# A change to a kernel

A Trainium2 kernel in raw Bass. Each change is traced through the code before it is run; then its result is given, and at the end why.

## The inputs

From the reference program:

~~~python
D_MODEL = 1024
BATCH = 1
SEQ = 256
DEPTH = 1
N_META = 16
NORM_EPS = 1e-6
HG_HEADS = 8
HG_DK = D_MODEL // HG_HEADS
HG_DV = D_MODEL // HG_HEADS
HG_WIDTH = HG_HEADS * HG_DK
HG_CHUNK = 16
MLA_HEADS = 8
QK_NOPE = 128
QK_ROPE = 64
V_HEAD = 128
Q_LORA = 256
KV_LORA = 256
ROPE_THETA = 10000.0
ATTN_BLOCK = 128
FFN_HIDDEN = ((8 * D_MODEL + 3 * 256 - 1) // (3 * 256)) * 256
IN_SIZES = (HG_WIDTH, HG_WIDTH, HG_WIDTH, HG_WIDTH,
            Q_LORA, KV_LORA, QK_ROPE,
            D_MODEL, D_MODEL)
IN_COLS = sum(IN_SIZES)
DEPTH_2 = 2
D_MIX = D_MODEL
D_CONV = D_MIX // 2
CONV_WIDTH = 31
N_HEADS = 8
HEAD_DIM = 64
D_ATTN = N_HEADS * HEAD_DIM
N_IDX_HEADS = 8
IDX_DIM = 64
TOPK_MAX = 256
Q_BLOCK = 64
POS_BLOCK = 128
LN_EPS = 1e-5
IDX_SCALE = IDX_DIM ** -0.5
IDX_W_SCALE = N_IDX_HEADS ** -0.5
DEEPNORM_ALPHA = (2.0 * DEPTH_2) ** 0.25
DEEPNORM_BETA = (8.0 * DEPTH_2) ** -0.25
D_IN = sum(IN_SIZES_2)
_drawn_inputs = setup_inputs
def setup_inputs(seed=0):
    out = dict(first_inputs(seed))
    for name, value in second_inputs(seed + 1).items():
        if name != "x":
            out[name + "_2"] = value
    return out
def setup_inputs(seed=0):
    import zlib
    import numpy as np
    out = dict(_drawn_inputs(seed))
    spreads = {}
    factors = {'b_gate': 6.228,
     'lb_logits': 2.87,
     'q_a_norm_g': 4.014,
     'kv_a_norm_g': 3.595,
     'ffn_post_g': 2.691,
     'conv_b_2': 8.0,
     'conv_ln_g_2': 8.0,
     'conv_ln_b_2': 8.0,
     'post_ln_g_2': 3.706,
     'post_ln_b_2': 4.009}
    for name, (base, spread) in spreads.items():
        noise = np.random.default_rng([zlib.crc32(name.encode()), seed]).standard_normal(out[name].shape)
        drawn = base * np.exp(spread * noise) if base else spread * noise
        out[name] = __import__('jax').numpy.asarray(drawn.astype(out[name].dtype))
    for name, factor in factors.items():
        out[name] = (out[name] * factor).astype(out[name].dtype)
    return out
~~~

## The kernel

This version passes the check below. Parts that the changes do not touch are left out, as marked.

~~~python
from contextlib import ExitStack
import numpy as np
import concourse.bass as bass
from concourse import mybir
F32 = mybir.dt.float32
F32R = mybir.dt.float32r
U32 = mybir.dt.uint32
ALU = mybir.AluOpType
ACT = mybir.ActivationFunctionType
P = 128
META = 16
SEQ = 256
L = META + SEQ
D = 1024
DC = D // P
HEADS = 8
EPS_RMS = 1e-6
EPS_LN = 1e-5
NEG = -3.0e38
BIG = 3.0e38
LORA = 256
NOPE, ROPE, VDIM = 128, 64, 128
MLA_SCALE = float(NOPE + ROPE) ** -0.5
FFN = 2816
FC = FFN // P
FFN_ITEMS = FFN // 256
LEVELS = 7
GATE_COL = 4 * D + 2 * LORA + ROPE
DEPTH2 = 2
CONV_C = 512
CC = CONV_C // P
TAPS = 31
HD = 64
TOPK = min(256, L // 4)
ROUNDS = -(-TOPK // 8)
IDX_SCALE = float(HD) ** -0.5
IDX_W_SCALE = float(HEADS) ** -0.5
ATT_SCALE = float(HD) ** -0.5
ALPHA = (2.0 * DEPTH2) ** 0.25
COL2 = dict(a=0, g=512, zc=1024, q=1536, k=2048, v=2560, za=3072, qi=3584, ki=4096)
KEY_CHUNKS = [(0, 128), (128, 128), (256, 16)]
CONST = {}
# ... lines 43 to 47 left out
N_CONST = _at
def shape_constants():
    c = np.zeros((P, N_CONST), np.float32)
    def put(name, a):
        at, n = CONST[name]
        c[:a.shape[0], at:at + n] = a
# ... lines 54 to 75 left out
VEC_LIST = [("mix_pre_g", 8), ("mix_post_g", 8), ("ffn_pre_g", 8), ("ffn_post_g", 8), ("b_gate", 16),
            ("lb_logits", 16), ("hg_norm_g", 1), ("q_a_norm_g", 2), ("kv_a_norm_g", 2),
            ("conv_b_2", 8), ("conv_ln_g_2", 8), ("conv_ln_b_2", 8), ("post_ln_g_2", 16), ("post_ln_b_2", 16)]
VEC = {}
# ... lines 80 to 83 left out
N_VEC = _at
TAP_COL = [N_VEC, N_VEC + TAPS * CC]
N_COLS = N_VEC + 2 * TAPS * CC
SLOTS = 3
ITEM_N = 2048
def items(name, n):
    return [(f"{name}{i}", 1) for i in range(n)]
STREAM = (items("c", 2) + [("kpe", 2)] + items("hg", 2) + items("wqb", 2) + items("wkvb", 2) + items("hg", 16)[2:]
# ... lines 92 to 97 left out
def pieces(item):
    if item.startswith("ffo"):
        return [(P, 0, 0, 6, P), (P, 6, 0, 5, P)]
    if item == "kpe":
        return [(2 * ROPE, 0, 0, DC, 2 * ROPE)]
    if item[2:] == "kw":
        return [(2 * HD + HEADS, 0, 0, DC, 2 * HD), (2 * HD + HEADS, 0, 2 * HD, DC, HEADS)]
    return [(2 * P, 0, 0, DC, P), (2 * P, 0, P, DC, P)]
PAIRS, PIECE_N = 4, DC * P
PIECES = [(n, m) for n, _ in STREAM if not n.startswith(("wqb", "wkvb")) for m in range(len(pieces(n)))]
SPLIT = {x: i for i, x in enumerate(PIECES)}
MLA_N = 2 * HEADS
DSA_N = [3 * HEADS, 2 * HEADS]
DSA_LAG = 2
CLN_STEP = [n - 4 for n in DSA_N]
def part(name, c):
    return f"{name}{c // 2}", c % 2
def ffi_chunk(j, up):
    return f"ffi{j // 2 * 2 + up}", j % 2
def z_chunks(l, s):
    n = DSA_N[l] + DSA_LAG + 1
    return [("zc" if z < 4 else "za", z % 4) for z in range(s * 8 // n, (s + 1) * 8 // n)]
ORDER = [("start", i) for i in range(12)]
# ... lines 121 to 138 left out
CHUNK = {c: i for i, c in enumerate(ORDER)}
SLOT, USE, PREV = {}, {}, {}
# ... lines 141 to 148 left out
ENDS = {g: SPLIT[x] for x, g in CHUNK.items() if x in SPLIT}
MLA_USED = dict(wqb0=("wqb", 9), wqb1=("wqb", 11), wkvb0=("wkvb", 12), wkvb1=("wkvb", 13))
def bass_blocks(nc, a, out):
    ctx = ExitStack()
    with ctx:
        def sb(name, shape, dt=F32):
            return ctx.enter_context(nc.sbuf_tensor(name, shape, dt))
        sems = {}
        def sem(name):
            if name not in sems:
                sems[name] = ctx.enter_context(nc.semaphore(name))
            return sems[name]
        ring = sb("ring", [P, SLOTS, ITEM_N])
        w_hi, w_lo = sb("w_hi", [P, PAIRS, PIECE_N], F32R), sb("w_lo", [P, PAIRS, PIECE_N], F32R)
        x_hi, x_lo = sb("x_hi", [P, DC, L], F32R), sb("x_lo", [P, DC, L], F32R)
        u_t = sb("u_t", [P, 4, L])
        const = sb("const", [P, N_CONST])
        MEANS = (D, LORA, P, CONV_C)
# ... lines 167 to 169 left out
        small = sb("small", [P, 64])
        hT = sb("hT", [P, DC, L])
        keep = sb("keep", [P, 2048])
        ZONE_A, ZONE_B = 10752, 13440
# ... lines 174 to 177 left out
        def in_zone(name, at, *shape):
            return nc.alloc_sbuf_tensor_at(name, [P, *shape], F32R, offset=zone_at + 4 * at)
        sq = sb("sq", [P, 2, L])
        nrm = sb("nrm", [P, 2, L])
        hg_rs = u_t[:, :, :].rearrange("p a b -> p (a b)")[:, 0:4 * SEQ].rearrange("p (a b) -> p a b", a=2)
        class Zone:
            def __init__(self, t, at=0):
                self.t, self.at = t, at
            def __call__(self, *shape):
                n = int(np.prod(shape))
                v = self.t[:, self.at:self.at + n]
                self.at += n
                if len(shape) == 2:
                    v = v.rearrange("p (a b) -> p a b", b=shape[1])
                if len(shape) == 3:
                    v = v.rearrange("p (a b c) -> p a b c", b=shape[1], c=shape[2])
                return v
        PS = ctx.enter_context(nc.psum_tensor("PS", [P, 8, 512], F32))
        def cst(name, rows=P):
            at, n = CONST[name]
            return const[0:rows, at:at + n]
        ident, rotm, cosT, sinT = cst("ident"), cst("rot"), cst("cos"), cst("sin")
        def vec(name, c):
            return cols[:, VEC[name] + c:VEC[name] + c + 1]
        eps_rms, eps_ln = small[:, 0:1], small[:, 1:2]
# ... lines 203 to 206 left out
        hg = z(HEADS, SEQ)
# ... lines 208 to 230 left out
        y_hg = Zone(zoneA, 3 * HEADS * L)(HEADS, SEQ)
        y_hi, y_lo = in_zone("y_hi", ZONE_A, DC, SEQ), in_zone("y_lo", ZONE_A + DC * SEQ, DC, SEQ)
# ... lines 233 to 248 left out
        szc, sza = z(CC, L), z(CC, L)
# ... lines 250 to 256 left out
        ycat = z(DC, L)
# ... lines 258 to 262 left out
        def slot(name):
            return ring[:, SLOT[name], :]
        def w_ready(eng, name):
            eng.wait_ge(sem(f"slot{SLOT[name]}_full"), USE[name])
        def piece_views(i):
            name, m = PIECES[i]
            width, row, col, rows, n = pieces(name)[m]
            src = slot(name)[:, row * width:(row + rows) * width].rearrange("p (k n) -> p k n", n=width)[:, :, col:col + n]
            return (src,) + tuple(w[:, i % PAIRS, 0:n * rows].rearrange("p (k n) -> p k n", n=n) for w in (w_hi, w_lo))
        def out_of_psum(eng, name, m=0):
            eng.wait_ge(sem("chunk_out"), CHUNK[name, m] + 1)
        def tap_weight(l, j, c):
            return cols[:, TAP_COL[l] + CC * j + c:TAP_COL[l] + CC * j + c + 1]
        Q_TILES = [(META, P, META + P), (META + P, P, L)]
        MLA_STEPS = [(h, *t) for h in range(HEADS) for t in Q_TILES]
        O_TILES = [[(0, META, META)] + Q_TILES, Q_TILES]
        TURN_BANKS = (6, 7, 2, 3)
        O_AT = {META: 0, META + P: 1, 0: 2}
        DSA_STEPS = [[(h, *t) for h in range(HEADS) for t in O_TILES[l]] for l in range(DEPTH2)]
        CAUSAL = {0: "causal_m", META: "causal_0", META + P: "causal_1"}
        block = ctx.enter_context(nc.Block())
        @block.sync
        def _(sp):
# ... lines 286 to 290 left out
            def free(name):
                before = PREV[name]
                if before in MLA_USED:
                    sp.wait_ge(sem("chunk_done"), CHUNK[MLA_USED[before]] + 1)
                elif before is not None:
                    sp.wait_ge(sem("w_lo"), SPLIT[before, len(pieces(before)) - 1] + 1)
            def full(name, ins):
                ins.then_inc(sem(f"slot{SLOT[name]}_full"), 16)
            def kview(w):
                return w.rearrange("(k p) n -> p k n", p=P)
            def load(name, w, n):
                k = w.shape[1]
                free(name)
                full(name, sp.dma_start(slot(name)[:, 0:k * n].rearrange("p (k n) -> p k n", k=k), w))
            w_in = kview(a["w_in"][0])
            def load_cols(name, w, count, c0=0, first=0):
                for i in range(first, count):
                    load(f"{name}{i}", w[:, :, c0 + i * 256:c0 + (i + 1) * 256], 256)
# ... lines 309 to 319 left out
            def load_twice(name, w, n, cols_):
                free(name)
                dst = slot(name)[:, 0:DC * (n + 64)].rearrange("p (k n) -> p k n", k=DC)
                full(name, sp.dma_start(dst[:, :, 0:64], w[:, :, cols_:cols_ + 64]))
                full(name, sp.dma_start(dst[:, :, 64:64 + n], w[:, :, cols_:cols_ + n]))
# ... lines 325 to 352 left out
        def _(pe):
            mm = nc.tensor.matmul
            def bank_free(g):
                if g >= 2:
                    pe.wait_ge(sem("chunk_out"), g - 1)
            def done(ins):
                ins.then_inc(sem("chunk_done"), 1)
            def linear(g, lhs, rhs, n, k=DC, rows=P, ready=None):
                bank_free(g)
                for i in range(k):
                    if ready:
                        ready(i)
                    last = mm(PS[0:rows, g % 2, 0:n], lhs(i), rhs(i), start=(i == 0), stop=(i == k - 1))
                done(last)
            def split_ready(i):
                pe.wait_ge(sem("w_lo"), i + 1)
            def three(out_, hi_w, lo_w, hi_x, lo_x, start, stop):
                mm(out_, hi_w, hi_x, start=start, stop=False)
                mm(out_, hi_w, lo_x, start=False, stop=False)
                return mm(out_, lo_w, hi_x, start=False, stop=stop)
            def chunk(name, m, x, t0=0, ready=None):
                g = CHUNK[name, m]
                split_ready(SPLIT[name, m])
# ... lines 376 to 385 left out
            def x_ready(tag):
                return lambda i: pe.wait_ge(sem(f"lo_{tag}"), i + 1)
            def mean_of(dim):
                return means[:, MEANS.index(dim), :]
            def norm_step(tag, c, count, bank, n, dim=D, first=0):
                pe.wait_ge(sem(f"sq_{tag}"), first + c + 1)
                mm(PS[:, bank, 0:n], mean_of(dim), sq[:, (first + c) % 2, 0:n], start=(c == 0),
                   stop=(c == count - 1)).then_inc(sem(f"sum_{tag}"), 1)
            def norm_sum(tag, count, bank, n, dim=D):
                for c in range(count):
                    norm_step(tag, c, count, bank, n, dim)
            def linear_norm(tag, chunks, n):
                for c, chunk in enumerate(chunks):
                    chunk()
                    if c:
                        norm_step(tag, c - 1, len(chunks), 2, n)
                norm_step(tag, len(chunks) - 1, len(chunks), 2, n)
            X = (x_hi, x_lo)
# ... lines 404 to 460 left out
            def rope(tag, i, src):
                if i >= 2:
                    pe.wait_ge(sem(f"{tag}_rope_out"), i - 1)
                mm(PS[:, 6 + i % 2, 0:src.shape[1]], rotm, src, start=True, stop=True)\
                    .then_inc(sem(f"{tag}_rope"), 1)
# ... lines 466 to 468 left out
            def attention_step(i, tag, steps, s_mm, o_mm, p_buf, pt_buf, probs, lag, o_banks):
                n = len(steps)
                if i < n:
                    if i >= 2:
                        pe.wait_ge(sem(f"{tag}_masked"), i - 1)
                    s_mm(steps[i], PS[:, 2 + i % 2, :]).then_inc(sem(f"{tag}_scores"), 1)
                j = i - lag
                if 0 <= j < n:
                    h, q0, nq, nk = steps[j]
                    pe.wait_ge(sem(f"{tag}_{probs}"), j + 1)
                    if j >= 2:
                        pe.wait_ge(sem(f"{tag}_pt_out"), j - 1)
                    for x, (k0, kn_) in enumerate(KEY_CHUNKS):
                        m = min(kn_, nk - k0)
                        if m > 0:
                            last = nc.tensor.transpose(PS[0:m, 4 + j % 2, x * P:x * P + nq],
                                                       p_buf[0:nq, j % (lag + 1), k0:k0 + m], ident[0:nq, 0:nq])
                    last.then_inc(sem(f"{tag}_pt"), 1)
                j = i - lag - 1
                if 0 <= j < n:
                    h, q0, nq, nk = steps[j]
                    pe.wait_ge(sem(f"{tag}_pt_out"), j + 1)
                    if j >= len(o_banks):
                        pe.wait_ge(sem(f"{tag}_o_out"), j + 1 - len(o_banks))
                    used = [(x, min(kn_, nk - k0)) for x, (k0, kn_) in enumerate(KEY_CHUNKS) if nk > k0]
                    for x, m in used:
                        last = o_mm(h, x, m, nq, PS[:, o_banks[j % len(o_banks)], :], pt_buf[0:m, j % 2, x * P:x * P + nq],
                                    dict(start=(x == 0), stop=(x == used[-1][0])))
                    last.then_inc(sem(f"{tag}_o"), 1)
            def mla_scores(step, b):
                h, q0, nq, nk = step
                r = slice(64 * (h % 2), 64 * (h % 2) + 64)
                mm(b[:, 0:nk], qn[:, h, q0 - META:q0 - META + nq], kn[:, h, 0:nk], start=True, stop=False)
                return mm(b[:, 0:nk], qpr[r, h // 2, q0 - META:q0 - META + nq], kpr[r, 0:nk], start=False, stop=True)
            def mla_out(h, x, m, nq, b, p_t, ends):
                return mm(b[:, 0:nq], vM[0:m, x, h * VDIM:(h + 1) * VDIM], p_t, **ends)
# ... lines 505 to 588 left out
            for l in range(DEPTH2):
                T = f"L{l}"
# ... lines 591 to 634 left out
                def dsa_scores(step, b):
                    h, q0, nq, nk = step
                    r = slice(64 * (h % 2), 64 * (h % 2) + 64)
                    return mm(b[0:nq, 0:nk], q2r[r, h // 2, q0:q0 + nq], k2r[r, h // 2, 0:nk], start=True, stop=True)
                def dsa_out(h, x, m, nq, b, p_t, ends):
                    return mm(b[0:nq, 0:HD], p_t, v2[0:m, x, h * HD:(h + 1) * HD], **ends)
                pe.wait_ge(sem("q_roped"), 8 * (l + 1))
                out_of_psum(pe, f"{T}vt", 2)
                for s in range(DSA_N[l] + DSA_LAG + 1):
                    attention_step(s, f"{T}att", DSA_STEPS[l], dsa_scores, dsa_out, at2_p, at2_pt, "exp", DSA_LAG, (6,))
                    if s == CLN_STEP[l]:
                        pe.wait_ge(sem(f"{T}tap"), CC * TAPS)
                        for c in range(CC):
                            last = mm(PS[:, 7, 0:n_q], mean_of(CONV_C), acc[:, c, q_from:L], start=(c == 0),
# ... lines 649 to 683 left out
        def _(pool):
            sub = nc.gpsimd.tensor_tensor
            def lo_items(first, last):
                for i in range(SPLIT[first, 0], SPLIT[last, len(pieces(last)) - 1] + 1):
                    src, hi_w, lo_w = piece_views(i)
                    if i < PAIRS:
                        pool.wait_ge(sem("first_w_hi"), i + 1)
                    else:
                        pool.wait_ge(sem("w_hi"), i - PAIRS + 1)
                    sub(lo_w, src, hi_w, ALU.subtract).then_inc(sem("w_lo"), 1)
            def lo_x(tag, c, dst, src, hi_):
                pool.wait_ge(sem(f"hi_{tag}"), c + 1)
                sub(dst, src, hi_, ALU.subtract).then_inc(sem(f"lo_{tag}"), 1)
            lo_items("c0", "c1")
            for c in range(DC):
# ... lines 699 to 721 left out
            for l in range(DEPTH2):
                T = f"L{l}"
# ... lines 724 to 731 left out
        def _(act):
            af = nc.scalar.activation
            def take(name, m, dst, f=ACT.Copy, rows=P, c0=0, n=L, view=None, count=True, **kw):
                g = CHUNK[name, m]
                act.wait_ge(sem("chunk_done"), g + 1)
                src = PS[0:rows, g % 2, c0:c0 + n]
                ins = af(dst, view(src) if view else src, f, **kw)
                if count:
                    ins.then_inc(sem("chunk_out"), 1)
                    if g in ENDS:
                        round_piece(ENDS[g] + PAIRS)
            def round_piece(i):
                if i < len(PIECES):
                    src, hi_w, _ = piece_views(i)
                    w_ready(act, PIECES[i][0])
                    af(hi_w, src, ACT.Copy).then_inc(sem("w_hi"), 1)
            def squares(tag, c, src, wait, n):
                wait()
                if c >= 2:
                    act.wait_ge(sem(f"sum_{tag}"), c - 1)
                af(sq[:, c % 2, 0:n], src, ACT.Square).then_inc(sem(f"sq_{tag}"), 1)
            def std(tag, sums, bank, eps, dst, guard=None):
                act.wait_ge(sem(f"sum_{tag}"), sums)
                act.wait_ge(sem("small"), 1)
                if guard:
                    act.wait_ge(*guard)
                af(dst, PS[:, bank, 0:dst.shape[1]], ACT.Sqrt, bias=eps).then_inc(sem(f"std_{tag}"), 1)
            for c in range(DC):
                take("start", c, hT[:, c, :])
# ... lines 761 to 764 left out
            for j, (at, n) in enumerate(((0, N_VEC), (TAP_COL[0], TAPS * CC), (TAP_COL[1], TAPS * CC))):
                take("start", DC + j, cols[:, at:at + n], n=n)
            take("start", DC + 3, vec_rows[:, 0, :], n=P)
            act.wait_ge(sem("lb_shift"), 2)
            af(lb_e0, lb_e0, ACT.Exp).then_inc(sem("lb_exp"), 1)
            af(lb_e1, lb_e1, ACT.Exp).then_inc(sem("lb_exp"), 1)
            for i in range(4):
                take(*part("c", i), c_raw[:, i, :])
            take("kpe", 0, kpe)
            for tag, first in (("cq", 0), ("ckv", 2)):
                for c in range(2):
                    def ready():
                        out_of_psum(act, *part("c", first + c))
                        if tag == "ckv":
                            act.wait_ge(sem("sum_cq"), 2)
# ... lines 780 to 790 left out
                    take("wkvb", HEADS + 2 * x + half, vM[0:n, x, half * 512:half * 512 + 512], rows=n, n=512)
            def attention_step(i, tag, steps, s_buf, p_buf, pt_buf, r_buf, o_of, lag, late):
                n = len(steps)
                if i < n:
                    h, q0, nq, nk = steps[i]
                    act.wait_ge(sem(f"{tag}_masked"), i + 1)
                    if i > lag:
                        act.wait_ge(sem(f"{tag}_pt"), i - lag)
                    af(p_buf[0:nq, i % (lag + 1), 0:nk], s_buf[0:nq, i % 2, 0:nk], ACT.Exp, scale=-1.0,
                       bias=r_buf[0:nq, i % 8, 0:1], accum_out=r_buf[0:nq, i % 8, 1:2])\
                        .then_inc(sem(f"{tag}_exp"), 1)
                j = i - lag
                if 0 <= j < n:
                    h, q0, nq, nk = steps[j]
                    act.wait_ge(sem(f"{tag}_pt"), j + 1)
                    if j >= 2:
                        act.wait_ge(sem(f"{tag}_o"), j - 1)
                    whole, rest = nk // P, nk % P
                    if whole:
                        v = pt_buf[:, j % 2, 0:whole * P].rearrange("p (x q) -> p x q", q=P)[:, :, 0:nq]
                        s = PS[:, 4 + j % 2, 0:whole * P].rearrange("p (x q) -> p x q", q=P)[:, :, 0:nq]
                        af(v, s, ACT.Copy)
                    af(pt_buf[0:rest, j % 2, whole * P:whole * P + nq],
                       PS[0:rest, 4 + j % 2, whole * P:whole * P + nq], ACT.Copy).then_inc(sem(f"{tag}_pt_out"), 1)
                j = i - lag - 1
                if 0 <= j < n:
                    h, q0, nq, nk = steps[j]
                    act.wait_ge(sem(f"{tag}_o"), j + 1)
                    dst = o_of(h, q0, nq)
                    if late:
                        act.wait_ge(sem(f"{tag}_inv"), j + 1)
                        af(dst, PS[0:nq, 6, 0:HD], ACT.Copy, scale=r_buf[0:nq, j % 8, 1:2])\
                            .then_inc(sem(f"{tag}_o_out"), 1)
                    else:
                        af(dst, PS[:, 6 + j % 2, 0:nq], ACT.Copy).then_inc(sem(f"{tag}_o_out"), 1)
                if i < n and not late:
                    h, q0, nq, nk = steps[i]
                    act.wait_ge(sem(f"{tag}_inv"), i + 1)
                    af(p_buf[0:nq, i % (lag + 1), 0:nk], p_buf[0:nq, i % (lag + 1), 0:nk], ACT.Copy,
                       scale=r_buf[0:nq, i % 8, 1:2]).then_inc(sem(f"{tag}_probs"), 1)
# ... lines 831 to 839 left out
            def take_gate(c):
                take(*part("gate", c), gates[:, c, :], ACT.Sigmoid, n=SEQ, bias=vec("b_gate", c))
# ... lines 842 to 851 left out
            for h in range(HEADS):
                act.wait_ge(sem("mla_o_out"), 2 * h + 2)
                af(x_hi[:, h, META:L], o_mla[:, h, :], ACT.Copy).then_inc(sem("hi_mla"), 1)
            for h in range(HEADS):
                take("kT", h, kT_tok[:, h, :], n=P, count=False)
# ... lines 857 to 859 left out
            for h in range(HEADS):
                take("S", h, S1[:, h, :], n=P, count=False)
                take("S", h, S2[:, h, :], c0=P, n=P)
            for h in range(HEADS):
                take("o", h, o_h[:, h, :], n=SEQ)
            for h in range(HEADS):
                squares("hg", h, o_h[:, h, :], lambda: out_of_psum(act, "o", h), SEQ)
                if h % 2:
                    std("hg", h + 1, 2 + h // 2, eps_rms, hg_rs[:, h // 2 % 2, :],
                        guard=(sem("y_hg"), h - 3) if h > 3 else (sem("lo_pre"), DC))
                    take(*part("mlo", 4 + h // 2), y_mla[:, 4 + h // 2, :], n=SEQ)
            act.wait_ge(sem("y_hg"), HEADS)
            for c in range(DC):
                take(*part("hgo", c), ya[:, c, :], n=SEQ)
            for c in range(DC):
# ... lines 875 to 877 left out
            for c in range(DC):
                def ready():
                    act.wait_ge(sem("h_mid"), c + 1)
                    act.wait_ge(sem("sum_post"), DC)
                squares("fpre", c, hT[:, c, META:L], ready, SEQ)
            std("fpre", DC, 3, eps_rms, nrm[:, 1, 0:SEQ])
            for j in range(FC):
                if j >= 4:
                    act.wait_ge(sem("lo_hid"), j - 3)
                take(*ffi_chunk(j, 0), hid[:, j % 4, :], ACT.Silu, n=SEQ)
                if j % 2:
                    for i in (j - 1, j):
                        if i >= 2:
                            act.wait_ge(sem("hi_hid"), i - 1)
                        take(*ffi_chunk(i, 1), up[:, i % 2, :], n=SEQ)
            for c in range(DC):
                for q in range(3):
                    act.wait_ge(sem("piece_done"), 3 * c + q + 1)
                    round_piece(SPLIT[f"ffo{2 * c + q // 2}", q % 2] + PAIRS)
                take("ffo", c, ffo[:, c, :], n=SEQ)
                round_piece(SPLIT[f"ffo{2 * c + 1}", 1] + PAIRS)
                squares("fpost", c, ffo[:, c, :], lambda: out_of_psum(act, "ffo", c), SEQ)
            std("fpost", DC, 2, eps_rms, nrm[:, 0, 0:SEQ])
            for l in range(DEPTH2):
                T = f"L{l}"
                q_from = 0 if l == 0 else META
                n_q = L - q_from
# ... lines 905 to 929 left out
                for s in range(DSA_N[l] + DSA_LAG + 1):
# ... lines 931 to 934 left out
                    if s == CLN_STEP[l] + 2:
                        for c in range(CC):
                            act.wait_ge(sem(f"{T}cln_centred"), c + 1)
                            af(cln_sq[:, c, 0:n_q], acc[:, c, q_from:L], ACT.Square).then_inc(sem(f"sq_{T}cln"), 1)
                    if s == CLN_STEP[l] + 4:
                        std(f"{T}cln", 1, 7, eps_ln, nrm[:, 0, 0:n_q])
                out_of_psum(act, *part(f"{T}za", 3))
                for g in (szc, sza):
                    af(g[:, :, q_from:L], g[:, :, q_from:L], ACT.Silu).then_inc(sem(f"{T}gates"), 1)
                for c in range(CC):
                    act.wait_ge(sem(f"{T}cln_scaled"), c + 1)
                    af(ycat[:, c, q_from:L], acc[:, c, q_from:L], ACT.Silu, scale=vec("conv_ln_g_2", 4 * l + c),
                       bias=vec("conv_ln_b_2", 4 * l + c)).then_inc(sem(f"{T}silu"), 1)
                for c in range(DC):
                    take(*part(f"{T}wo", c), zT[:, c, q_from:L], n=n_q)
                for c in range(DC):
                    squares(f"{T}pln", c, zT[:, c, q_from:L], lambda: act.wait_ge(sem(f"{T}pln_centred"), c + 1), n_q)
                std(f"{T}pln", DC, 5, eps_ln, nrm[:, 0, 0:n_q])
                for c in range(DC):
                    act.wait_ge(sem(f"{T}pln_scaled"), c + 1)
                    af(hT[:, c, q_from:L], zT[:, c, q_from:L], ACT.Identity, scale=vec("post_ln_g_2", 8 * l + c),
                       bias=vec("post_ln_b_2", 8 * l + c)).then_inc(sem("h_post"), 1)
            for t in range(2):
                for half in range(2):
                    take("out", 2 * t + half, out_tok[:, t, half * 512:half * 512 + 512], n=512)
        @block.vector
        def _(dve):
            v = nc.vector
            order = [0]
            def link(ins):
                order[0] += 1
                ins.then_inc(sem("dve_order"), 1)
                dve.wait_ge(sem("dve_order"), order[0])
            for i, dim in enumerate(MEANS):
                v.memset(means[:, i, :], 1.0 / dim).then_inc(sem("means"), 1)
            v.memset(small[:, 0:1], EPS_RMS)
            v.memset(small[:, 1:2], EPS_LN).then_inc(sem("small"), 1)
            for i in range(PAIRS):
                src, hi_w, _ = piece_views(i)
# ... lines 974 to 981 left out
            def rstd(tag, count, buf):
                dve.wait_ge(sem(f"std_{tag}"), count)
                link(v.reciprocal(buf, buf))
            def split(tag, dst, src):
                v.tensor_copy(dst, src).then_inc(sem(f"hi_{tag}"), 1)
            def norm_split(tag, name, src, rs, n, t0):
                for c in range(DC):
                    if c >= 4:
                        dve.wait_ge(sem(f"lo_{tag}"), c - 3)
                    link(v.scalar_tensor_tensor(out=u_t[:, c % 4, 0:n], in0=src(c), scalar=vec(name, c), in1=rs,
                                                op0=ALU.mult, op1=ALU.mult))
                    split(tag, x_hi[:, c, t0:t0 + n], u_t[:, c % 4, 0:n])
            rstd("pre", 1, nrm[:, 0, :])
            norm_split("pre", "mix_pre_g", lambda c: hT[:, c, :], nrm[:, 0, :], L, 0)
            dve.wait_ge(sem("lb_exp"), 2)
            link(v.tensor_tensor(lb_m, lb_e0, lb_e1, ALU.add))
            link(v.reciprocal(lb_m, lb_m))
            link(v.tensor_tensor(lb, lb_e0, lb_m, ALU.mult))
            link(v.tensor_scalar(oml, lb, -1.0, 1.0, ALU.mult, ALU.add))
            for tag, b, first, name in (("cq", 0, 0, "q_a_norm_g"), ("ckv", 1, 2, "kv_a_norm_g")):
                rstd(tag, 1, nrm[:, b, :])
                for c in range(2):
                    v.scalar_tensor_tensor(out=c_nrm[:, first + c, :], in0=c_raw[:, first + c, :],
                                           scalar=vec(name, c), in1=nrm[:, b, :],
                                           op0=ALU.mult, op1=ALU.mult).then_inc(sem("c_nrm"), 1)
            def rope(tag, i, src, dst, t0, n, ta, tb):
                v.tensor_tensor(ta[:, i % 2, 0:n], src, cosT[:, t0:t0 + n], ALU.mult)
                dve.wait_ge(sem(f"{tag}_rope"), i + 1)
                v.tensor_tensor(tb[:, i % 2, 0:n], PS[:, 6 + i % 2, 0:n], sinT[:, t0:t0 + n], ALU.mult)\
                    .then_inc(sem(f"{tag}_rope_out"), 1)
                dve.wait_ge(sem(f"{tag}_rope_out"), i + 1)
                v.tensor_tensor(dst, ta[:, i % 2, 0:n], tb[:, i % 2, 0:n], ALU.add).then_inc(sem(f"{tag}_roped"), 1)
            dve.wait_ge(sem("tables_in"), 16)
            out_of_psum(dve, "wqb", 11)
# ... lines 1016 to 1018 left out
            def attention_step(i, tag, steps, scale, mask_of, s_buf, r_buf, lag):
                if i < len(steps):
                    h, q0, nq, nk = steps[i]
                    dve.wait_ge(sem(f"{tag}_scores"), i + 1)
                    if i >= 2:
                        dve.wait_ge(sem(f"{tag}_exp"), i - 1)
                    v.tensor_tensor_reduce(out=s_buf[0:nq, i % 2, 0:nk], in0=PS[0:nq, 2 + i % 2, 0:nk],
                                           in1=mask_of(q0, nq, nk), scale=-scale, scalar=BIG,
                                           op0=ALU.add, op1=ALU.min,
                                           accum_out=r_buf[0:nq, i % 8, 0:1]).then_inc(sem(f"{tag}_masked"), 1)
                j = i - lag
                if 0 <= j < len(steps):
                    nq = steps[j][2]
                    dve.wait_ge(sem(f"{tag}_exp"), j + 1)
                    v.reciprocal(r_buf[0:nq, j % 8, 1:2], r_buf[0:nq, j % 8, 1:2]).then_inc(sem(f"{tag}_inv"), 1)
            def forget(h):
                out_of_psum(dve, *part("hg", HEADS + h))
                v.tensor_scalar(hf[:, h, :], hf[:, h, :], oml[:, h:h + 1], lb[:, h:h + 1], ALU.mult, ALU.add)\
                    .then_inc(sem("f_ready"), 1)
# ... lines 1038 to 1058 left out
            for lv in range(LEVELS + 1):
                for half in range(2):
                    for b in range(2):
# ... lines 1062 to 1066 left out
                        if lv == 0:
                            v.tensor_tensor(dst, src, m, ALU.mult).then_inc(sem("level_masked"), 1)
                        else:
                            v.copy_predicated(dst, m.bitcast(U32), src).then_inc(sem("level_masked"), 1)
                    hs = slice(4 * half, 4 * half + 4)
                    if lv == 0:
# ... lines 1073 to 1077 left out
                    B = 1 << (lv - 1)
# ... lines 1079 to 1100 left out
                    link(v.tensor_tensor(nxt, lo1, hi1, ALU.mult))
                    v.tensor_tensor(k_lo, k_lo, hi_, ALU.mult).then_inc(sem("level_ready"), 1)
            for h in range(HEADS):
                out_of_psum(dve, "S", h)
                v.scalar_tensor_tensor(out=S2[:, h, :], in0=S1[:, h, :], scalar=t128[:, h, 0:1], in1=S2[:, h, :],
                                       op0=ALU.mult, op1=ALU.add).then_inc(sem("state"), 1)
            def gate_mla(c):
                out_of_psum(dve, *part("mlo", c))
                v.tensor_tensor(y_mla[:, c, :], y_mla[:, c, :], gates[:, DC + c, :], ALU.mult)\
                    .then_inc(sem("b_gated"), 1)
            for c in range(4):
                gate_mla(c)
            dve.wait_ge(sem("chunk_done"), CHUNK["o", HEADS - 1] + 1)
            for h in range(HEADS):
                if h % 2 == 0:
                    rstd("hg", h // 2 + 1, hg_rs[:, h // 2 % 2, :])
                link(v.scalar_tensor_tensor(out=o_h[:, h, :], in0=o_h[:, h, :], scalar=vec("hg_norm_g", 0),
                                            in1=hg_rs[:, h // 2 % 2, h % 2 * SEQ:h % 2 * SEQ + SEQ], op0=ALU.mult, op1=ALU.mult))
                v.tensor_tensor(y_hg[:, h, :], o_h[:, h, :], hg[:, h, :], ALU.mult).then_inc(sem("y_hg"), 1)
                dve.wait_ge(sem("y_hg"), h + 1)
                split("hg", y_hi[:, h, :], y_hg[:, h, :])
            for c in range(4, DC):
                gate_mla(c)
            dve.wait_ge(sem("b_gated"), DC)
            dve.wait_ge(sem("chunk_done"), CHUNK["mlo3", 1] + 1)
            for c in range(DC):
                out_of_psum(dve, *part("hgo", c))
# ... lines 1128 to 1131 left out
            for c in range(DC):
                link(v.scalar_tensor_tensor(out=mixed[:, c, :], in0=mixed[:, c, :], scalar=vec("mix_post_g", c),
                                            in1=nrm[:, 0, 0:SEQ], op0=ALU.mult, op1=ALU.mult))
                v.tensor_tensor(hT[:, c, META:L], hT[:, c, META:L], mixed[:, c, :], ALU.add).then_inc(sem("h_mid"), 1)
            rstd("fpre", 1, nrm[:, 1, 0:SEQ])
            norm_split("fpre", "ffn_pre_g", lambda c: hT[:, c, META:L], nrm[:, 1, 0:SEQ], SEQ, META)
            for j in range(FC):
                out_of_psum(dve, *ffi_chunk(j, 1))
                link(v.tensor_tensor(hid[:, j % 4, :], hid[:, j % 4, :], up[:, j % 2, :], ALU.mult))
# ... lines 1141 to 1143 left out
            for c in range(DC):
                link(v.scalar_tensor_tensor(out=ffo[:, c, :], in0=ffo[:, c, :], scalar=vec("ffn_post_g", c),
                                            in1=nrm[:, 0, 0:SEQ], op0=ALU.mult, op1=ALU.mult))
                v.tensor_tensor(hT[:, c, META:L], hT[:, c, META:L], ffo[:, c, :], ALU.add).then_inc(sem("h_ready"), 1)
                dve.wait_ge(sem("h_ready"), c + 1)
                split("L0h", x_hi[:, c, :], hT[:, c, :])
            v.memset(upad[:, :, 0:TAPS - 1], 0.0)
            v.memset(top8[:, :, :], NEG)
            for l in range(DEPTH2):
                T = f"L{l}"
# ... lines 1154 to 1164 left out
                for s in range(16):
# ... lines 1166 to 1170 left out
                    v.scalar_tensor_tensor(out=score[:, t, 0:nk], in0=relu[:, s % 2, 0:nk], scalar=idx_w[:, t, h:h + 1],
                                           in1=cst(CAUSAL[q0]) if h == 0 else score[:, t, 0:nk],
                                           op0=ALU.mult, op1=ALU.add).then_inc(sem("score"), 1)
                dve.wait_ge(sem("score"), 16 * (l + 1))
                for r in range(ROUNDS):
                    for t in range(2):
                        nk = Q_TILES[t][2]
                        v.max(top8[:, t, :], score[:, t, 0:nk]).then_inc(sem("top"), 1)
                    for t in range(2):
                        nk = Q_TILES[t][2]
# ... lines 1181 to 1186 left out
                    if r >= ROUNDS - CC:
                        c = r - (ROUNDS - CC)
                        out_of_psum(dve, *part(f"{T}g", c))
                        v.tensor_tensor(upad[:, c, TAPS - 1:TAPS - 1 + L], upad[:, c, TAPS - 1:TAPS - 1 + L],
                                        gsig[:, c, :], ALU.mult).then_inc(sem(f"{T}gated"), 1)
                for t in range(2):
                    q0, nq, nk = Q_TILES[t]
                    link(v.tensor_scalar(sel[:, t, 0:nk], score[:, t, 0:nk], NEG, NEG, ALU.not_equal, ALU.mult))
                    link(v.tensor_tensor(sel[:, t, 0:nk], sel[:, t, 0:nk], cst(CAUSAL[q0]), ALU.min))
                def taps(first, last):
                    for j in range(first, last):
                        for c in range(CC):
                            w = tap_weight(l, j, c)
                            if j == 0:
                                ins = v.tensor_scalar(acc[:, c, :], upad[:, c, 0:L], w, vec("conv_b_2", 4 * l + c),
                                                      ALU.mult, ALU.add)
                            else:
                                dve.wait_ge(sem(f"{T}tap"), CC * (j - 1) + c + 1)
                                ins = v.scalar_tensor_tensor(out=acc[:, c, :], in0=upad[:, c, j:j + L], scalar=w,
                                                             in1=acc[:, c, :], op0=ALU.mult, op1=ALU.add)
                            ins.then_inc(sem(f"{T}tap"), 1)
                dve.wait_ge(sem(f"{T}gated"), CC)
                for i in range(8):
                    if i >= 4:
# ... lines 1211 to 1215 left out
                def centre(tag, count, src, bank_):
                    dve.wait_ge(sem(f"{tag}_mean"), 1)
                    for c in range(count):
                        v.tensor_tensor(src(c), src(c), PS[:, bank_, 0:n_all], ALU.subtract).then_inc(sem(f"{tag}_centred"), 1)
                def scale(tag, count, src):
                    rstd(tag, 1, nrm[:, 0, 0:n_all])
                    dve.wait_ge(sem(f"sq_{tag}"), count)
                    for c in range(count):
                        v.tensor_tensor(src(c), src(c), nrm[:, 0, 0:n_all], ALU.mult).then_inc(sem(f"{tag}_scaled"), 1)
                for s in range(CLN_STEP[l] + 6):
                    attention_step(s, f"{T}att", DSA_STEPS[l], ATT_SCALE,
                                   lambda q0, nq, nk: cst("causal_m")[0:nq, :] if q0 == 0
                                   else sel[:, (q0 - META) // P, 0:nk], at2_s, at2_r, 1)
# ... lines 1229 to 1232 left out
                        centre(f"{T}cln", CC, lambda c: acc[:, c, q_from:L], 7)
                    if s == CLN_STEP[l] + 5:
                        scale(f"{T}cln", CC, lambda c: acc[:, c, q_from:L])
                dve.wait_ge(sem("chunk_done"), CHUNK[f"{T}za1", 1] + 1)
                dve.wait_ge(sem(f"{T}gates"), 2)
                for c in range(CC):
                    dve.wait_ge(sem(f"{T}silu"), c + 1)
                    link(v.tensor_tensor(ycat[:, c, q_from:L], ycat[:, c, q_from:L], szc[:, c, q_from:L], ALU.mult))
                    split(f"{T}y", x_hi[:, c, q_from:L], ycat[:, c, q_from:L])
                for c in range(CC):
                    dve.wait_ge(sem(f"{T}o_turned"), c + 1)
                    v.tensor_tensor(ycat[:, CC + c, q_from:L], PS[:, TURN_BANKS[c], q_from:L], sza[:, c, q_from:L],
                                    ALU.mult).then_inc(sem(f"{T}o_gated"), 1)
                    dve.wait_ge(sem(f"{T}o_gated"), c + 1)
                    split(f"{T}y", x_hi[:, CC + c, q_from:L], ycat[:, CC + c, q_from:L])
                for c in range(DC):
                    out_of_psum(dve, *part(f"{T}wo", c))
                    v.scalar_tensor_tensor(out=zT[:, c, q_from:L], in0=hT[:, c, q_from:L], scalar=ALPHA,
# ... lines 1251 to 1255 left out
_INS = ["x", "meta_tokens", "w_in", "b_gate", "lb_logits", "hg_norm_g", "w_hg_o", "q_a_norm_g", "w_q_b",
# ... lines 1257 to 1259 left out
def kernel(**inputs):
# ... lines 1261 to 1266 left out
    for name in _INS + ["constants"]:
        arr = shape_constants() if name == "constants" else _np.ascontiguousarray(inputs[name])
        arrays[f"in_{name}"] = arr
        args[name] = nc.dram_tensor(f"in_{name}", arr.shape, _mybir.dt.from_np(arr.dtype), kind="ExternalInput").ap()
    out = nc.dram_tensor("out", (1, SEQ, D), F32, kind="ExternalOutput").ap()
# ... lines 1272 to 1275 left out
~~~

## The check

Each version is built for the chip and then run in the instruction-level simulator with its race detector on. The run must end, and the outputs must be finite and agree with the reference within bounds. A version can fail by a data race, a semaphore race, a deadlock, NaN or inf, wrong values, a read of memory that it has not written, or a refusal by the build. The simulator fills memory that was never written with NaN and refuses most reads of bytes that still belong to an earlier tile.

## Change 1, to the kernel above

~~~diff
--- before.py
+++ after.py
@@ -109,7 +109,7 @@
 MLA_N = 2 * HEADS
 DSA_N = [3 * HEADS, 2 * HEADS]
 DSA_LAG = 2
-CLN_STEP = [n - 4 for n in DSA_N]
+CLN_STEP = [DSA_N[0] - 6, DSA_N[1] - 4]
 def part(name, c):
     return f"{name}{c // 2}", c % 2
 def ffi_chunk(j, up):
@@ -745,6 +745,12 @@
                     src, hi_w, _ = piece_views(i)
                     w_ready(act, PIECES[i][0])
                     af(hi_w, src, ACT.Copy).then_inc(sem("w_hi"), 1)
+            def warm(f):
+                act.wait_ge(sem("small"), 1)
+                af(small[:, 4:5], small[:, 0:1], f)
+            def split(tag, c, dst, src, ready):
+                act.wait_ge(*ready)
+                af(dst, src, ACT.Copy).then_inc(sem(f"hi_{tag}"), 1)
             def squares(tag, c, src, wait, n):
                 wait()
                 if c >= 2:
@@ -765,9 +771,12 @@
             for j, (at, n) in enumerate(((0, N_VEC), (TAP_COL[0], TAPS * CC), (TAP_COL[1], TAPS * CC))):
                 take("start", DC + j, cols[:, at:at + n], n=n)
             take("start", DC + 3, vec_rows[:, 0, :], n=P)
+            for c in range(DC):
+                split("pre", c, x_hi[:, c, :], u_t[:, c % 4, :], (sem("u"), c + 1))
             act.wait_ge(sem("lb_shift"), 2)
             af(lb_e0, lb_e0, ACT.Exp).then_inc(sem("lb_exp"), 1)
             af(lb_e1, lb_e1, ACT.Exp).then_inc(sem("lb_exp"), 1)
+            warm(ACT.Sqrt)
             for i in range(4):
                 take(*part("c", i), c_raw[:, i, :])
             take("kpe", 0, kpe)
@@ -791,7 +800,7 @@
                     take("wkvb", HEADS + 2 * x + half, vM[0:n, x, half * 512:half * 512 + 512], rows=n, n=512)
             def attention_step(i, tag, steps, s_buf, p_buf, pt_buf, r_buf, o_of, lag, late):
                 n = len(steps)
-                if i < n:
+                def exp():
                     h, q0, nq, nk = steps[i]
                     act.wait_ge(sem(f"{tag}_masked"), i + 1)
                     if i > lag:
@@ -799,6 +808,8 @@
                     af(p_buf[0:nq, i % (lag + 1), 0:nk], s_buf[0:nq, i % 2, 0:nk], ACT.Exp, scale=-1.0,
                        bias=r_buf[0:nq, i % 8, 0:1], accum_out=r_buf[0:nq, i % 8, 1:2])\
                         .then_inc(sem(f"{tag}_exp"), 1)
+                if i < n and not late:
+                    exp()
                 j = i - lag
                 if 0 <= j < n:
                     h, q0, nq, nk = steps[j]
@@ -823,6 +834,8 @@
                             .then_inc(sem(f"{tag}_o_out"), 1)
                     else:
                         af(dst, PS[:, 6 + j % 2, 0:nq], ACT.Copy).then_inc(sem(f"{tag}_o_out"), 1)
+                if i < n and late:
+                    exp()
                 if i < n and not late:
                     h, q0, nq, nk = steps[i]
                     act.wait_ge(sem(f"{tag}_inv"), i + 1)
@@ -860,6 +873,7 @@
             for h in range(HEADS):
                 take("S", h, S1[:, h, :], n=P, count=False)
                 take("S", h, S2[:, h, :], c0=P, n=P)
+            warm(ACT.Sqrt)
             for h in range(HEADS):
                 take("o", h, o_h[:, h, :], n=SEQ)
             for h in range(HEADS):
@@ -868,7 +882,8 @@
                     std("hg", h + 1, 2 + h // 2, eps_rms, hg_rs[:, h // 2 % 2, :],
                         guard=(sem("y_hg"), h - 3) if h > 3 else (sem("lo_pre"), DC))
                     take(*part("mlo", 4 + h // 2), y_mla[:, 4 + h // 2, :], n=SEQ)
-            act.wait_ge(sem("y_hg"), HEADS)
+            for h in range(HEADS):
+                split("hg", h, y_hi[:, h, :], y_hg[:, h, :], (sem("y_hg"), h + 1))
             for c in range(DC):
                 take(*part("hgo", c), ya[:, c, :], n=SEQ)
             for c in range(DC):
@@ -881,6 +896,9 @@
                     act.wait_ge(sem("sum_post"), DC)
                 squares("fpre", c, hT[:, c, META:L], ready, SEQ)
             std("fpre", DC, 3, eps_rms, nrm[:, 1, 0:SEQ])
+            warm(ACT.Silu)
+            for c in range(DC):
+                split("fpre", c, x_hi[:, c, META:L], u_t[:, c % 4, 0:SEQ], (sem("u"), DC + c + 1))
             for j in range(FC):
                 if j >= 4:
                     act.wait_ge(sem("lo_hid"), j - 3)
@@ -890,6 +908,7 @@
                         if i >= 2:
                             act.wait_ge(sem("hi_hid"), i - 1)
                         take(*ffi_chunk(i, 1), up[:, i % 2, :], n=SEQ)
+            warm(ACT.Sqrt)
             for c in range(DC):
                 for q in range(3):
                     act.wait_ge(sem("piece_done"), 3 * c + q + 1)
@@ -898,6 +917,8 @@
                 round_piece(SPLIT[f"ffo{2 * c + 1}", 1] + PAIRS)
                 squares("fpost", c, ffo[:, c, :], lambda: out_of_psum(act, "ffo", c), SEQ)
             std("fpost", DC, 2, eps_rms, nrm[:, 0, 0:SEQ])
+            for c in range(DC):
+                split("L0h", c, x_hi[:, c, :], hT[:, c, :], (sem("h_ready"), c + 1))
             for l in range(DEPTH2):
                 T = f"L{l}"
                 q_from = 0 if l == 0 else META
@@ -945,6 +966,10 @@
                     act.wait_ge(sem(f"{T}cln_scaled"), c + 1)
                     af(ycat[:, c, q_from:L], acc[:, c, q_from:L], ACT.Silu, scale=vec("conv_ln_g_2", 4 * l + c),
                        bias=vec("conv_ln_b_2", 4 * l + c)).then_inc(sem(f"{T}silu"), 1)
+                act.wait_ge(sem("chunk_done"), CHUNK[f"{T}za1", 1] + 1)
+                for c in range(DC):
+                    split(f"{T}y", c, x_hi[:, c, q_from:L], ycat[:, c, q_from:L], (sem("y"), DC * l + c + 1))
+                warm(ACT.Sqrt)
                 for c in range(DC):
                     take(*part(f"{T}wo", c), zT[:, c, q_from:L], n=n_q)
                 for c in range(DC):
@@ -984,15 +1009,14 @@
                 link(v.reciprocal(buf, buf))
             def split(tag, dst, src):
                 v.tensor_copy(dst, src).then_inc(sem(f"hi_{tag}"), 1)
-            def norm_split(tag, name, src, rs, n, t0):
+            def norm(tag, name, src, rs, n):
                 for c in range(DC):
                     if c >= 4:
                         dve.wait_ge(sem(f"lo_{tag}"), c - 3)
-                    link(v.scalar_tensor_tensor(out=u_t[:, c % 4, 0:n], in0=src(c), scalar=vec(name, c), in1=rs,
-                                                op0=ALU.mult, op1=ALU.mult))
-                    split(tag, x_hi[:, c, t0:t0 + n], u_t[:, c % 4, 0:n])
+                    v.scalar_tensor_tensor(out=u_t[:, c % 4, 0:n], in0=src(c), scalar=vec(name, c), in1=rs,
+                                           op0=ALU.mult, op1=ALU.mult).then_inc(sem("u"), 1)
             rstd("pre", 1, nrm[:, 0, :])
-            norm_split("pre", "mix_pre_g", lambda c: hT[:, c, :], nrm[:, 0, :], L, 0)
+            norm("pre", "mix_pre_g", lambda c: hT[:, c, :], nrm[:, 0, :], L)
             dve.wait_ge(sem("lb_exp"), 2)
             link(v.tensor_tensor(lb_m, lb_e0, lb_e1, ALU.add))
             link(v.reciprocal(lb_m, lb_m))
@@ -1117,8 +1141,6 @@
                 link(v.scalar_tensor_tensor(out=o_h[:, h, :], in0=o_h[:, h, :], scalar=vec("hg_norm_g", 0),
                                             in1=hg_rs[:, h // 2 % 2, h % 2 * SEQ:h % 2 * SEQ + SEQ], op0=ALU.mult, op1=ALU.mult))
                 v.tensor_tensor(y_hg[:, h, :], o_h[:, h, :], hg[:, h, :], ALU.mult).then_inc(sem("y_hg"), 1)
-                dve.wait_ge(sem("y_hg"), h + 1)
-                split("hg", y_hi[:, h, :], y_hg[:, h, :])
             for c in range(4, DC):
                 gate_mla(c)
             dve.wait_ge(sem("b_gated"), DC)
@@ -1134,7 +1156,7 @@
                                             in1=nrm[:, 0, 0:SEQ], op0=ALU.mult, op1=ALU.mult))
                 v.tensor_tensor(hT[:, c, META:L], hT[:, c, META:L], mixed[:, c, :], ALU.add).then_inc(sem("h_mid"), 1)
             rstd("fpre", 1, nrm[:, 1, 0:SEQ])
-            norm_split("fpre", "ffn_pre_g", lambda c: hT[:, c, META:L], nrm[:, 1, 0:SEQ], SEQ, META)
+            norm("fpre", "ffn_pre_g", lambda c: hT[:, c, META:L], nrm[:, 1, 0:SEQ], SEQ)
             for j in range(FC):
                 out_of_psum(dve, *ffi_chunk(j, 1))
                 link(v.tensor_tensor(hid[:, j % 4, :], hid[:, j % 4, :], up[:, j % 2, :], ALU.mult))
@@ -1145,8 +1167,6 @@
                 link(v.scalar_tensor_tensor(out=ffo[:, c, :], in0=ffo[:, c, :], scalar=vec("ffn_post_g", c),
                                             in1=nrm[:, 0, 0:SEQ], op0=ALU.mult, op1=ALU.mult))
                 v.tensor_tensor(hT[:, c, META:L], hT[:, c, META:L], ffo[:, c, :], ALU.add).then_inc(sem("h_ready"), 1)
-                dve.wait_ge(sem("h_ready"), c + 1)
-                split("L0h", x_hi[:, c, :], hT[:, c, :])
             v.memset(upad[:, :, 0:TAPS - 1], 0.0)
             v.memset(top8[:, :, :], NEG)
             for l in range(DEPTH2):
@@ -1222,7 +1242,7 @@
                     dve.wait_ge(sem(f"sq_{tag}"), count)
                     for c in range(count):
                         v.tensor_tensor(src(c), src(c), nrm[:, 0, 0:n_all], ALU.mult).then_inc(sem(f"{tag}_scaled"), 1)
-                for s in range(CLN_STEP[l] + 6):
+                for s in range(max(CLN_STEP[l] + 6, DSA_N[l] + 1)):
                     attention_step(s, f"{T}att", DSA_STEPS[l], ATT_SCALE,
                                    lambda q0, nq, nk: cst("causal_m")[0:nq, :] if q0 == 0
                                    else sel[:, (q0 - META) // P, 0:nk], at2_s, at2_r, 1)
@@ -1233,18 +1253,15 @@
                         centre(f"{T}cln", CC, lambda c: acc[:, c, q_from:L], 7)
                     if s == CLN_STEP[l] + 5:
                         scale(f"{T}cln", CC, lambda c: acc[:, c, q_from:L])
-                dve.wait_ge(sem("chunk_done"), CHUNK[f"{T}za1", 1] + 1)
                 dve.wait_ge(sem(f"{T}gates"), 2)
                 for c in range(CC):
                     dve.wait_ge(sem(f"{T}silu"), c + 1)
-                    link(v.tensor_tensor(ycat[:, c, q_from:L], ycat[:, c, q_from:L], szc[:, c, q_from:L], ALU.mult))
-                    split(f"{T}y", x_hi[:, c, q_from:L], ycat[:, c, q_from:L])
+                    v.tensor_tensor(ycat[:, c, q_from:L], ycat[:, c, q_from:L], szc[:, c, q_from:L], ALU.mult)\
+                        .then_inc(sem("y"), 1)
                 for c in range(CC):
                     dve.wait_ge(sem(f"{T}o_turned"), c + 1)
                     v.tensor_tensor(ycat[:, CC + c, q_from:L], PS[:, TURN_BANKS[c], q_from:L], sza[:, c, q_from:L],
-                                    ALU.mult).then_inc(sem(f"{T}o_gated"), 1)
-                    dve.wait_ge(sem(f"{T}o_gated"), c + 1)
-                    split(f"{T}y", x_hi[:, CC + c, q_from:L], ycat[:, CC + c, q_from:L])
+                                    ALU.mult).then_inc(sem("y"), 1)
                 for c in range(DC):
                     out_of_psum(dve, *part(f"{T}wo", c))
                     v.scalar_tensor_tensor(out=zT[:, c, q_from:L], in0=hT[:, c, q_from:L], scalar=ALPHA,
~~~

### Trace

**Step 1. Hunks in order.**
- `CLN_STEP` goes from [20, 12] to [18, 12]; it places the conv layer-norm work on PE, ACT and DVE.
- ACT gains `warm` (reads `small[:, 0:1]`, writes `small[:, 4:5]`) and `split` (waits, copies, increments `hi_{tag}`).
- ACT splits "pre" from `u_t` to `x_hi` on `sem("u")`, then `warm(Sqrt)`.
- ACT `attention_step` moves the exponential to the end of the step when `late`.
- ACT splits "hg" into `y_hi`, replacing the wait `y_hg >= 8`; it splits "fpre", "L0h" and "{T}y", with more `warm` calls.
- DVE `norm_split` becomes `norm`, which increments `u`; the DVE splits for "hg", "L0h" and "y" go.
- The DVE attention range becomes `max(CLN_STEP[l] + 6, DSA_N[l] + 1)`.
- DVE drops its `za1` wait; `o_gated` becomes `sem("y")`.

**Step 2. Loop ranges.** Layer 0: max(24, 25) = 25 trips, s = 0..24. The last reciprocal is j = 23 at s = 24, and `scale` at s = 23 is inside. Layer 1: max(18, 17) = 18, with `scale` at 17 inside. Without the max, layer 0 would miss `inv` 24, which ACT awaits for j = 23. The max closes it.

**Step 3. Earlier CLN.** PE at s = 18 waits `tap >= CC * TAPS` = 124. DVE must issue all taps by its step 18, since its step 19 waits `scores >= 20`, which PE issues after that wait. The lines that spread taps over the steps are not printed, so this count cannot be formed. From there, ACT squares at s = 20, `std` at 22, DVE `scale` at 23. ACT `std` at 22 needs only the PE sum of squares fed by ACT step 20, and DVE awaits `std` only after its attention step 23. Bank 7 is shared with no attention output, since `o_banks` is `(6,)`. No cycle appears in the printed part.

**Step 4. Late exponential.** Can moving it behind the output copy close a cycle? Take i = 10.
- ACT awaits `pt >= 9`: PE step 10 transposes j = 8 after `exp >= 9`, given by ACT step 8.
- ACT awaits `o >= 8`: PE step 10, j = 7, needs `pt_out >= 8` (ACT step 9) and `o_out >= 7` (ACT step 9).
- ACT awaits `inv >= 8`: DVE step 8, after `exp >= 8`.
- exp(10) awaits `masked >= 11`: DVE step 10, needing `scores >= 11` (PE, before its transposes) and `exp >= 9`.

Every supplier lies earlier. At i = 0 the j parts are skipped; at i = 23 the same pattern holds, and i = 24..26 only drain. Slot 10 % 3 was last read by the transpose of step 7; `pt >= i - lag` = 8 covers steps 0..7. Row 10 % 8 of `r_buf` was last used by step 2, whose copy ACT issued at step 5. Both reuses are held.

**Step 5. `u` and `u_t`.** Only DVE increments `u`: 8 for "pre", then 9..16 for "fpre"; the waits are `c + 1` and `DC + c + 1`, matching. `u_t` slot 0 is rewritten at c = 4 after `lo_pre >= 1`. Pool gives that after `hi_pre >= 1`, which is ACT's finished read, so the one wait covers both readers. At c = 7 the wait is `lo >= 4`, slot 3. For progress, ACT's "pre" splits sit before `lb_shift` and the "c" takes, while DVE awaits `lb_exp` after the norm. Pool first handles four pieces, gated by `first_w_hi` rather than ACT's `w_hi`. It drains.

**Step 6. `hg_rs` shares `u_t`.** The first hg `std` has guard `lo_pre >= 8`, which implies all ACT and Pool reads. The "fpre" writes come on DVE after its linked reads of `hg_rs`.

**Step 7. `x_hi` writes now from ACT.** "fpre" overwrites data that the mix chunks read; ACT has taken `mix` chunk 7, hence awaited its `chunk_done`. "L0h" overwrites data of the ffi chunks, all taken by ACT. "{T}y" follows `chunk_done` of `za1`. Pool's earlier reads precede those PE chunks through `lo_*`. The operand form, an ACT Copy into F32R `x_hi`, already appears for "mla", and ScalarE may write SBUF.

**Step 8. `y_hi`.** DVE formerly wrote it after `chunk_done` of `o` 7. ACT has run `take("o", 7)`, and each split awaits `y_hg >= h + 1`, behind DVE's earlier work on its FIFO queue. All hg `std` calls precede the splits, so DVE can produce all eight. The last split awaits `y_hg >= 8` before any hgo take, replacing the deleted wait.

**Step 9. Source reuse.** ACT reads `y_hg`, `hT` and `ycat` later than DVE did. Pool's `lo_x` waits for `hi_{tag}` and reads the same source, so users ordered behind `lo_*` are behind ACT too. The `y_hg` and `ycat` consumers reach later writers through PE chunks. `hT` is next changed on ACT's own `h_post`, after the wo chunks.

**Step 10. `y` and the lost DVE waits.** Layer 0 gives 1..8, layer 1 gives 9..16; waits `DC*l + c + 1` agree. Does DVE now run ahead of `za1`? It awaits `gates >= 2`, which ACT issues after `out_of_psum` of za 3, so that chunk is finished. ACT's splits c = 4..7 need `o_turned` from PE, fed by `o_out` that ACT has already given. No printed line still waits for `o_gated`. The removed `h_ready` wait protected only the deleted DVE copy; later DVE reads of `hT` follow the chunk chain begun by ACT's wait on `h_ready`. The `upad` and `top8` memsets now follow the last add directly.

**Step 11. `warm`.** `small >= 1` comes from the second memset; the first lies ahead on the same queue, and existing `std` reads use the same signal. The input 1e-6 is finite under Sqrt and Silu. Does `small[:, 4:5]` overlap the `lb_*` columns? Their placement is not printed; the tensor has 64 columns, so room exists, but an overlap would race with DVE. The Trainium skill's ScalarE page says that a load is put before every activation that needs one, so the preloads cannot alter values.

**Step 12. Weighing.** No printed count or order fails. The riskiest new access is ACT's read of `u_t` against DVE's slot reuse, closed by `dve.wait_ge(sem(f"lo_{tag}"), c - 3)` with Pool waiting on `hi_{tag}`. What remains is the unprinted tap schedule, where a mismatch would deadlock, and column 4 of `small`. The forecast is a pass.

Verdict before the run: it passes the check (chance of passing: 82 in 100).

### Result

The version passed the check.

## Why change 1 passed

A near version deadlocked:

~~~text
DeadlockException: Deadlock detected!
simulate(): machine quiescent with 51 timeline(s) still parked — deadlock:
  core 0 I-10175: parked on SemWait { wait: SyncWait { sync_type: semaphore, id: 222, ant_name: Some("L0att_inv"), wait_mode: sem_ge_imm, wait_value: Some(24), wait_reg: None }, receive_overhead_ns: 8 }
  core 0 I-11907: parked on SemWait { wait: SyncWait { sync_type: semaphore, id: 225, ant_name: Some("L0gates"), wait_mode: sem_ge_imm, wait_value: Some(2), wait_reg: None }, receive_overhead_ns: 11 }
[cut]
~~~

From that version to this one:

~~~diff
--- before.py
+++ after.py
@@ -1243,5 +1243,5 @@
                     for c in range(count):
                         v.tensor_tensor(src(c), src(c), nrm[:, 0, 0:n_all], ALU.mult).then_inc(sem(f"{tag}_scaled"), 1)
-                for s in range(CLN_STEP[l] + 6):
+                for s in range(max(CLN_STEP[l] + 6, DSA_N[l] + 1)):
                     attention_step(s, f"{T}att", DSA_STEPS[l], ATT_SCALE,
                                    lambda q0, nq, nk: cst("causal_m")[0:nq, :] if q0 == 0
~~~

The place where this change could most easily have broken is the DVE loop that runs the attention steps. `CLN_STEP[0]` drops from 20 to 18. With the old range `CLN_STEP[l] + 6`, layer 0 would run s = 0..23. The reciprocal for step j is issued at `j = i - lag` with lag 1, so the last one would be j = 22 and `L0att_inv` would stop at 23.

ACT waits for `inv` at `j + 1`, and `DSA_STEPS[0]` has 24 entries, so its last wait asks for 24. The new range `max(CLN_STEP[l] + 6, DSA_N[l] + 1)` is max(24, 25) = 25. Step s = 24 then issues j = 23 and the 24th increment. Layer 1 keeps 18 trips and needs 17 for its reciprocals.

The near version differs only in that range. Its message shows I-10175 parked on `L0att_inv` >= 24. It also shows I-11907 parked on `L0gates` >= 2. ACT increments that semaphore only after its attention loop, so this is likely DVE waiting at `dve.wait_ge(sem(f"{T}gates"), 2)` behind the parked ACT. The rule comes from the code: where each increment adds 1, a wait needs as many increments as it names. The message confirms it. Before the change, 20 + 6 = 26 trips covered the 25 needed for the reciprocals.

The trace in hindsight. The forecast was right. Step 2 decided it: it counted 25 trips, the last reciprocal at s = 24, and named the missing `inv` 24 without the max, which is what the near run shows. The pass settles, for the simulator, two doubts: the tap schedule that step 3 could not count did not deadlock, and no race was reported on column 4 of `small`, whose neighbours step 11 could not see. Steps 3 and 11 rested on left-out lines, and parts of steps 7 to 9 lean on consumers whose lines are only partly printed. Nothing about the chip is settled; not run.

To carry over. When a constant that places side work also sets the trip count of a lagged loop, recount the last increment of each semaphore the loop supplies against the largest wait on it in the other engine.
